# A change to a kernel

A Trainium2 kernel in raw Bass. Each change is traced through the code before it is run; then its result is given, and at the end why.

## The inputs

From the reference program:

~~~python
D_MODEL = 1024
BATCH = 1
SEQ = 1024
DEPTH = 2
CHUNK = 64
N_META = 16
Q_BLOCK = 128
A_HEADS = 4
A_DH = 64
A_DV = 2 * A_DH
A_QK = A_HEADS * 2 * A_DH
A_W = A_HEADS * A_DV
B_HEADS = 8
B_DH = 64
B_W = B_HEADS * B_DH
EVEN_W = A_W + B_W
EVEN_SPLITS = (A_QK, A_QK, A_W, A_W, B_W, B_W, B_W, B_W)
EVEN_IN = 2 * A_QK + 2 * A_W + 4 * B_W
C_HEADS = 8
C_NOPE = 128
C_ROPE = 64
C_DV = 128
C_QK = C_NOPE + C_ROPE
Q_LORA = 512
KV_LORA = 256
C_W = C_HEADS * C_DV
ODD_SPLITS = (Q_LORA, KV_LORA, C_ROPE, C_W)
ODD_IN = Q_LORA + KV_LORA + C_ROPE + C_W
ROPE_THETA = 10000.0
LN_EPS = 1e-5
RMS_EPS = 1e-6
ALPHA = (2.0 * DEPTH) ** 0.25
BETA = (8.0 * DEPTH) ** -0.25
N_EVEN = (DEPTH + 1) // 2
N_ODD = DEPTH // 2
kernel_name = "hybrid_diff_stickbreak_mla_streaming"
_drawn_inputs = setup_inputs
def setup_inputs(seed: int = 0) -> dict:
    key = jax.random.key(seed)
    k = jax.random.split(key, 18)
    n = jax.random.normal
    f32 = jnp.float32
    return {
        "x": n(k[0], (BATCH, SEQ, D_MODEL), f32),
        "meta": n(k[1], (N_META, D_MODEL), f32),
        "ln_g": 1.0 + 0.02 * n(k[2], (DEPTH, D_MODEL), f32),
        "ln_b": 0.02 * n(k[3], (DEPTH, D_MODEL), f32),
        "ev_w_in": n(k[4], (N_EVEN, D_MODEL, EVEN_IN), f32) * D_MODEL ** -0.5,
        "ev_w_out": n(k[5], (N_EVEN, EVEN_W, D_MODEL), f32) * (EVEN_W ** -0.5 * BETA),
        "ev_lam_q1": 0.1 * n(k[6], (N_EVEN, A_DH), f32),
        "ev_lam_k1": 0.1 * n(k[7], (N_EVEN, A_DH), f32),
        "ev_lam_q2": 0.1 * n(k[8], (N_EVEN, A_DH), f32),
        "ev_lam_k2": 0.1 * n(k[9], (N_EVEN, A_DH), f32),
        "ev_subln": 1.0 + 0.02 * n(k[10], (N_EVEN, A_DV), f32),
        "od_w_in": n(k[11], (N_ODD, D_MODEL, ODD_IN), f32) * D_MODEL ** -0.5,
        "od_q_norm": 1.0 + 0.02 * n(k[12], (N_ODD, Q_LORA), f32),
        "od_w_uq": n(k[13], (N_ODD, Q_LORA, C_HEADS * C_QK), f32) * Q_LORA ** -0.5,
        "od_kv_norm": 1.0 + 0.02 * n(k[14], (N_ODD, KV_LORA), f32),
        "od_w_ukv": n(k[15], (N_ODD, KV_LORA, C_HEADS * (C_NOPE + C_DV)), f32) * KV_LORA ** -0.5,
        "od_w_out": n(k[16], (N_ODD, C_W, D_MODEL), f32) * (C_W ** -0.5 * BETA),
    }
def setup_inputs(seed=0):
    import zlib
    import numpy as np
    out = dict(_drawn_inputs(seed))
    spreads = {}
    factors = {'meta': 4.227,
     'ev_lam_q1': 64.0,
     'ev_lam_k1': 6.28,
     'ev_lam_q2': 4.479,
     'ev_lam_k2': 8.0,
     'ev_subln': 8.0,
     'od_q_norm': 8.0,
     'od_w_uq': 2.98,
     'od_kv_norm': 8.0}
    for name, (base, spread) in spreads.items():
        noise = np.random.default_rng([zlib.crc32(name.encode()), seed]).standard_normal(out[name].shape)
        drawn = base * np.exp(spread * noise) if base else spread * noise
        out[name] = jnp.asarray(drawn.astype(out[name].dtype))
    for name, factor in factors.items():
        out[name] = (out[name] * factor).astype(out[name].dtype)
    return out
~~~

## The kernel

This version passes the check below. Parts that the changes do not touch are left out, as marked.

~~~python
import concourse.bass as bass
from concourse import mybir
from collections import namedtuple
from contextlib import ExitStack
import math
import numpy as np
F32 = mybir.dt.float32
F32R = mybir.dt.float32r
BF16 = mybir.dt.bfloat16
ALU = mybir.AluOpType
ACT = mybir.ActivationFunctionType
AX_X = mybir.AxisListType.X
META, SEQ, D = 16, 1024, 1024
TOK = META + SEQ
KD = D // 128
CHUNK = 64
CHUNKS = [(0, 352), (352, 344), (696, 344)]
# ... lines 18 to 20 left out
A_UNITS, B_UNITS, HEADS = 4, 4, 8
UNITS = A_UNITS + B_UNITS
# ... lines 23 to 30 left out
QL_T, KVL_T = 4, 2
# ... lines 32 to 48 left out
def proj_cols(s):
    c0, w = CHUNKS[s[3]]
    return (META, w - META) if s[1] in ("g1", "qn", "qr") and s[3] == 0 else (c0, w)
# ... lines 52 to 64 left out
NO_HI = ("v0", "vn", "cq", "ckv")
# ... lines 66 to 83 left out
GROUPS, TSTEPS = make_groups()
# ... lines 85 to 92 left out
def chunk_of(i):
    q0, _ = query_cols(i)
    return next(c for c, (c0, w) in enumerate(CHUNKS) if q0 + 128 <= c0 + w)
# ... lines 96 to 98 left out
def queries(u, chunks):
    qn = proj("qn", u)[chunks]
# ... lines 101 to 142 left out
BEFORE, WITHIN = [before_attention(n) for n in range(2)], [in_attention(n) for n in range(2)]
PROJ = [s for s in BEFORE[0] + WITHIN[0] + BEFORE[1] + WITHIN[1] if s[0] == "P"]
TILES = [[s[1:3] for s in BEFORE[n] + WITHIN[n] if s[0] == "P" and s[1] != "rms0" and s[3] == 0] for n in range(2)]
O_STEPS = [("O", 0, b) for b in [META_Q] + list(range(NB))] + [("O", 1, b) for b in range(NB)]
# ... lines 147 to 149 left out
STATIONARY = WEIGHTS
# ... lines 151 to 158 left out
class Lines:
# ... lines 160 to 165 left out
    def put(self, engine, line, step, ns, after=(), tail=0, table=None):
        self.lines.setdefault((engine, line), []).append((step, ns, [k for k in after if k], tail, table))
# ... lines 168 to 177 left out
    def run(self):
        while True:
# ... lines 180 to 196 left out
            step, ns, _, tail, table = self.lines[engine, line].pop(0)
# ... lines 198 to 211 left out
def weave(layer):
    L = Lines(len(TURN_BANKS[layer]), "exp" if layer else None)
# ... lines 214 to 220 left out
        c0, w = CHUNKS[c]
# ... lines 222 to 231 left out
    def evacuated(s):
        return ("dve", s) if s in within else None
    for n, s in enumerate(s_steps):
        _, t, m, c = s
        g, i, slot = TSTEPS[t]
        _, kind, u, head, _ = GROUPS[g]
        chunks = score_chunks(i)
        w = chunks[c][1]
        after = [freed(s_steps[n - len(banks)])] if n >= len(banks) else []
        if m == 0 and c == 0 and head == 0:
            cq = chunk_of(i)
# ... lines 243 to 272 left out
    for g in groups:
        _, kind, u, head, blocks = GROUPS[g]
        turns = turns_of(blocks)
        for k, tiles in enumerate(turns):
# ... lines 277 to 287 left out
            step = ("T", g, k)
# ... lines 289 to 325 left out
        kind, u = WEIGHTS[n]
# ... lines 327 to 331 left out
            stored = [("sp", ("Y", unit_groups(layer, UNITS - 2)[-1]))]
# ... lines 333 to 341 left out
    for at, k in enumerate(WO_ORDER[layer]):
        gone = ("pe", within[-1]) if layer == 0 or k < QL_T else ("pe", ("P", "vn", HEADS - 1, 2)) if k < QL_T + KVL_T else None
        pre_x = unit_groups(0, UNITS - 2)[-1]
        pre_x = ("pe", ("X", pre_x, len(turns_of(GROUPS[pre_x][4])) - 1))
        if layer == 0 and k < EARLY_WO:
            gone = last_score(UNITS - 2, 2) if k < 2 else pre_x
        if layer and k >= QL_T + KVL_T:
            gone = last_score(HEADS - 4, 2)
        y_in = ("sp", ("LW", n0 + 1)) if layer and k < QL_T else None
# ... lines 351 to 357 left out
    if layer == 0:
        for k in range(3):
            v = ("VT", 0, 0, k)
            L.put("pe", "V", v, 330, [], 170)
# ... lines 362 to 367 stand in the diff
        before = [read(within[turn[s] - 2])] if turn[s] >= 2 else []
        ready = []
        end = []
        if kind == "rms0":
            L.put("pe", "p", s, 4 * pe_ns(w), before + [("act", ("SQ", u))], 170)
        else:
# ... lines 374 to 377 left out
            if kind in ("q0", "qn", "qr") and u >= 1:
                end = [last_score(u - 1, c)]
            if kind in ("v0", "vn") and u >= 1:
                end = [("pe", ("VT", layer, u - 1, 2))]
            steps = 3 * KT_OF[kind]
            for j in range(steps):
                L.put("pe", "p", s if j == steps - 1 else (*s, j), pe_ns(w),
                      (before + ready if j == 0 else []) + (end if j == steps - 1 else []), 170)
        a, d = {"k0": (700, 870), "q0": (700, 870), "g0": (360, 440), "g1": (360, 440), "rms0": (0, 580),
                "kn": (360, 440), "qn": (360, 440), "qr": (1450, 2700)}.get(kind, (0, 440))
        if kind not in NO_HI:
            wait = []
            if kind == "g0" and c == 0 and u >= 1:
                wait = [("dve", ("P", "rms0", u - 1, 2)) if u - 1 < A_UNITS else ("pool", ("Y", unit_groups(0, u - 1)[-1]))]
            if kind == "qr":
                older = [r for r in within[:turn[s]] if r[1] == "qr"]
                wait = [evacuated(older[-1])] if older else []
            table = {"g0": "exp" if u < A_UNITS else "sigmoid", "rms0": "log"}.get(kind)
            if kind == "rms0":
                L.put("act", "P", ("R", *s), 460, [("pe", s)], 100, "log")
                if c == 2:
                    L.put("act", "P", s, 950, [("act", ("R", *s))], 100, "exp")
# ... lines 400 to 409 stand in the diff
            old = unit_groups(layer, u - 2)[-1] if u >= 2 else None
# ... lines 411 to 420 left out
    o_ready = [("pool", ("V", WEIGHT_AT["y", O_AT[first_o]])), evacuated(within[-1])]
    split = [(WO_OWNER[layer][k], ("WO", layer, k)) for k in OUT_TILES[layer]]
    for n, o in enumerate(FILLS[layer]):
# ... lines 424 to 429 left out
        if layer:
            L.put("sp", "O", o, 200, [last_score(HEADS - 2, 2), ("pool", ("V", n0))], 5000)
# ... lines 432 to 449 left out
    for layer in range(2):
# ... lines 451 to 469 left out
ORDER = make_orders()
assert max(n for n, s in enumerate(ORDER["dve"]) if s[0] == "S" and kind_of(s[1]) == "A") < \
    ORDER["dve"].index(("C", FIRST_B))
WO_AT = {(n, k): [s for s in ORDER[WO_OWNER[n][k]] if s[0] == "WO"].index(("WO", n, k)) + 1
         for n in range(2) for k in range(KD)}
PTURN = {s: n for n, s in enumerate(PROJ)}
N_CONSTS = 6
SLOT = {s: n % 2 for n, s in enumerate(STATIONARY)}
TURN_BEFORE, TURN_BANK = {}, {}
_bank_turns = {}
for _s in PROJ:
    TURN_BANK[_s] = PTURN[_s] % 2
    TURN_BEFORE[_s] = _bank_turns.get(TURN_BANK[_s])
    _bank_turns[TURN_BANK[_s]] = PTURN[_s]
# ... lines 484 to 489 left out
Q_COPY = count_before(PROJ, lambda s: s[1] in ("q0", "qr"))
# ... lines 491 to 497 stand in the diff
    if _s[0] == "S":
# ... lines 499 to 503 left out
for _s in ORDER["act"]:
# ... lines 505 to 509 left out
for _s in ORDER["pe"]:
# ... lines 511 to 539 left out
GATED = {g: n + 1 for n, g in enumerate(g for g in B_GROUPS if GROUPS[g][3] == 1)}
# ... lines 541 to 544 left out
STORES = [s for s in ORDER["sp"] if s[0] in ("F", "Y")]
STORE_AT = {s: n for n, s in enumerate(STORES)}
LAT_SUMS = [(kind, c, j) for kind, c in LAT_NORMS for j in range(LAT_TILES[kind])]
LAT_SQ_AT = {s: n for n, s in enumerate(LAT_SUMS)}
# ... lines 549 to 554 stand in the diff
                 qnorm, kvnorm, dist, masks, rope, out):
    yd = nc.dram_tensor("y_scratch", (2, UNITS, 128, TOK), F32, kind="Internal").ap()
    gd = nc.dram_tensor("gate_scratch", (HEADS, 128, TOK), F32, kind="Internal").ap()
    hd = nc.dram_tensor("h1_scratch", (SEQ, D), F32, kind="Internal").ap()
    ctx = ExitStack()
    with ctx:
# ... lines 561 to 628 left out
        kpe = sb("kpe", [128, TOK], F32R, st)
        rtmp = sb("rtmp", [128, 2, 352], F32, st)
        kpe2 = sb("kpe2", [128, TOK], F32R, st)
        lsq = rtmp
# ... lines 633 to 642 left out
        lat = {"ncq": (0, QL_T, 1), "nckv": (QL_T, KVL_T, 1 + QL_T)}
# ... lines 644 to 647 left out
        def weights_of(layer, rows, g, slot, a, b):
            if layer == 0:
                return pb[rows, g % 2, slot, a:b]
# ... lines 651 to 657 stand in the diff
            y_done y_half y_evac ln_stats ln_root h_ready h_half h_last h_stored_0 h_stored_1
            act_step dve_step pool_step""".split()
        S = {n: sem(n) for n in names}
        def raw_out(layer, k):
            return pre[k // 2][:, k % 2, :] if layer == 0 and k < EARLY_WO else woraw[:, 1, k, 0:D]
        def lat_bank(kind, c):
            return bank[(2 if kind == "ncq" else 5) + c]
# ... lines 665 to 699 left out
        LAST0 = last_turn("g0", UNITS - 1)
        LAST1 = last_turn("qn", HEADS - 1)
# ... lines 702 to 707 left out
        def _(sp):
# ... lines 709 to 725 left out
            def out_weight(layer, k):
                if layer == 0 and k == 0:
                    sp.wait_ge(S["s_done"], S_CHUNK[GROUP_STEPS[unit_groups(0, UNITS - 2)[-1]][-1], 0, 2] + 1)
# ... lines 729 to 733 left out
                if layer and k == QL_T:
                    sp.wait_ge(S["proj_done"], last_turn("vn", HEADS - 1) + 1)
                if k == (0 if layer else EARLY_WO):
                    sp.wait_ge(S["proj_done"], (LAST1 if layer else LAST0) + 1)
# ... lines 738 to 740 left out
            for n, (k0, kn, c0, w) in enumerate(X_PIECES):
# ... lines 742 to 750 left out
            for s in ORDER["sp"]:
# ... lines 752 to 755 left out
                if s[0] == "P":
                    if s == ("P", "cq", 0, 0):
                        sp.wait_ge(S["tr_lo"], T_TURN[("O", 0, NB - 1), 1] + 1)
# ... lines 759 to 765 stand in the diff
                        u = s[1]
                        sp.wait_ge(S["unit_done"], u + 1)
# ... lines 768 to 777 left out
                if s[0] == "L":
                    if s[1] == 0:
                        all_arrived(sp, "g_stored", HEADS)
                    else:
                        sp.wait_ge(S["o_evac"], unit_groups(1, s[1] - 1)[-1] + 1)
                    sp.dma_start(gate1[:, META:TOK], gd[s[1], :, META:TOK]).then_inc(S["g_loaded"], 16)
# ... lines 784 to 790 stand in the diff
                    sp.dma_start(g_, lng[layer:layer + 1, :].to_broadcast([128, D])).then_inc(S["lnp_in"], 16)
                    sp.dma_start(b_, lnb[layer:layer + 1, :].to_broadcast([128, D])).then_inc(S["lnp_in"], 16)
                if s[0] == "O":
# ... lines 794 to 801 left out
                    elif layer:
                        sp.wait_ge(S["s_done"], S_CHUNK[GROUP_STEPS[unit_groups(1, HEADS - 2)[-1]][-1], 0, 2] + 1)
# ... lines 804 to 811 left out
        def _(pool):
            step = [0]
# ... lines 814 to 827 left out
            def split_weights(upto):
                while split_[0] <= min(upto, len(WEIGHTS) - 1):
# ... lines 830 to 833 left out
                    if i >= 2:
                        before = STATIONARY[i - 2]
                        if before[0] == "y":
                            pool.wait_ge(S["y_done"], before[1] + 1)
                        else:
                            pool.wait_ge(S["proj_done"], last_turn(*before) + 1)
# ... lines 840 to 865 left out
            def clear_meta_values(layer):
                if layer == 0:
                    pool.wait_ge(S["x_split"], len(X_PIECES))
                else:
                    pool.wait_ge(S["proj_done"], last_turn("g1", HEADS - 1) + 1)
# ... lines 871 to 901 left out
            def copy_queries(s):
# ... lines 903 to 909 stand in the diff
                        to, from_ = qst[64:128, m, :, cc], qst[0:64, m, :, cc]
                    elif m == 0:
                        to, from_ = qpe[64:128, m, 0, cc], qpe[0:64, m, 0, cc]
                    else:
                        to, from_ = qpe[0:64, m, 0, cc], qpe[64:128, m, 0, cc]
# ... lines 915 to 917 left out
                ins.then_inc(S["q_copied"], 1)
                pool.wait_ge(S["q_copied"], Q_COPY[s])
            def hide_keys():
# ... lines 921 to 926 left out
                    ins = nc.gpsimd.tensor_scalar(to[:, :, half, :], one_row, MASKED * half, 1.0, ALU.mult, ALU.mult)
# ... lines 928 to 934 stand in the diff
                if u > A_UNITS + 1:
# ... lines 936 to 946 left out
            def gate_group(g):
# ... lines 948 to 954 stand in the diff
                gated[0] = GATED[g]
# ... lines 956 to 961 left out
            for s in ORDER["pool"]:
                if s == ("P", "v0", 0, 0):
                    clear_meta_values(0)
                if s == ("P", "kpe", 0, 0):
                    hide_keys()
                if s[0] == "W":
                    split_weights(s[1])
                    if s[1] == WEIGHT_AT["qn", 0]:
                        clear_meta_values(1)
                if s[0] == "P" and s[1] in ("q0", "qr"):
                    copy_queries(s)
                if s[0] == "LM" and s[3] == LAT_TILES[s[1]] - 2:
                    (t0, nt, _), (c0, w) = lat[s[1]], CHUNKS[s[2]]
                    tiles, cc = slice(t0, t0 + nt), slice(c0, c0 + w)
                    pool.wait_ge(S["lat_norm"], LAT_NORM_AT[s[1:3]] + 1)
                    split(big[:, 0, tiles, cc], big[:, 1, tiles, cc], lraw[:, tiles, cc]).then_inc(S["lat_split"], 1)
# ... lines 978 to 1018 left out
        def v_parts(s, part):
# ... lines 1020 to 1024 left out
            cuts = [(slice(0, META), 0, 1), (slice(0, 128), 1, 3)] if k == 0 else [(slice(0, 128), 0, 3)]
# ... lines 1026 to 1031 left out
        def _(act):
            A = nc.scalar.activation
            def split_x():
                for n, (k0, kn, c0, w) in enumerate(X_PIECES):
                    if n == len(X_PIECES) - 2:
                        evacuate(PROJ[0])
                    act.wait_ge(S[f"x_in_{n}"], 16)
                    ks = slice(k0, k0 + kn)
                    A(big[:, 0, ks, c0:c0 + w], xin[:, ks, c0:c0 + w], ACT.Copy).then_inc(S["x_hi"], 1)
            def square(kind, c, j):
# ... lines 1042 to 1049 stand in the diff
                    act.wait_ge(S["lat_add"], LAT_ADD_AT[before, c_, LAT_TILES[before] - 1] + 1)
                if g and j == 1:
                    act.wait_ge(S["lat_sum"], g)
                if j > 1:
                    act.wait_ge(S["lat_add"], LAT_ADD_AT[kind, c, j - 1] + 1)
                A(lsq[:, (g + min(j, 1)) % 2, 0:w], lraw[:, t0 + j, c0:c0 + w], ACT.Square).then_inc(S["lat_sq"], 1)
            def root(kind, c):
                src = lat_bank(kind, c)[:, 0:CHUNKS[c][1]]
                act.wait_ge(S["lat_sum"], LAT_NORM_AT[kind, c] + 1)
                A(src, src, ACT.Sqrt, bias=eps[:, 0:1], scale=1.0 / (128 * lat[kind][1])).then_inc(S["lat_root"], 1)
            def evacuate(s):
                _, kind, u, c = s
                if kind in NO_HI + ("rms0",):
                    return
                turn = PTURN[s]
                c0, w = proj_cols(s)
                cc = slice(c0, c0 + w)
                src = bank[TURN_BANK[s]]
                act.wait_ge(S["proj_done"], turn + 1)
                if kind == "k0":
                    for m in range(2):
                        ins = A(kst[0:64, u % 2, m, cc], src[64 * m:64 * m + 64, 0:w], ACT.Copy)
                elif kind == "q0":
                    for m in range(2):
                        ins = A(qst[0:64, m, 0, cc], src[64 * m:64 * m + 64, 0:w], ACT.Copy, scale=q_scale(u))
# ... lines 1075 to 1081 stand in the diff
                        ins = A(gate[:, cc], src[:, 0:w], ACT.Tanh, scale=0.5)
                    else:
                        ins = A(gate[:, cc], src[:, 0:w], ACT.Sigmoid)
                elif kind == "g1":
                    if c == 0 and u >= 2:
                        arrived(act, "g_stored", u - 2)
# ... lines 1088 to 1097 stand in the diff
                elif kind == "kn":
                    ins = A(kh[:, u % 2, 0, cc], src[:, 0:w], ACT.Copy)
                elif kind == "qn":
                    ins = A(qh[:, 0, cc], src[:, 0:w], ACT.Copy)
                ins.then_inc(S["proj_hi"], 1)
            def mean_log(s):
                _, _, u, c = s
                c0, w = CHUNKS[c]
                act.wait_ge(S["proj_done"], PTURN[s] + 1)
                A(sq[:, c0:c0 + w], bank[TURN_BANK[s]][:, 0:w], ACT.Ln, bias=eps[:, 0:1], scale=1.0 / 128)\
                    .then_inc(S["rms_log"], 1)
            def inverse_root(u):
                act.wait_ge(S["rms_log"], len(CHUNKS) * (u + 1))
                A(sq[:, :], sq[:, :], ACT.Exp, scale=-0.5).then_inc(S["rms_inverse"], 1)
            def out_weight(layer, k):
                act.wait_ge(S[f"wo_in_{k}"], 16 * (layer + 1))
                if layer == 0 and k == 0:
                    act.wait_ge(S["proj_done"], LAST0 + 1)
# ... lines 1116 to 1160 left out
            def turned_weights(g, k):
                R = bufs(GROUPS[g][0])["ring"]
# ... lines 1163 to 1167 left out
                A(R[0:rows, r % NRING, 0, 0:w], bank[T_BANK[t]][0:rows, 0:w], ACT.Copy).then_inc(S["tr_hi"], 1)
# ... lines 1169 to 1255 left out
        def _(dve):
            V = nc.vector
            step = [0]
            def then(ins):
                step[0] += 1
                ins.then_inc(S["dve_step"], 1)
                dve.wait_ge(S["dve_step"], step[0])
            def constants():
                dve.wait_ge(S["consts"], 16 * N_CONSTS)
                for j in range(2):
                    then(V.tensor_tensor_reduce(out=lamv[:, 2 * j, :], in0=lamv[:, 2 * j, :], in1=lamv[:, 2 * j + 1, :],
                                                scale=1.0, scalar=0.0, op0=ALU.mult, op1=ALU.add,
                                                accum_out=small[:, 62 + j:63 + j]))
                then(V.tensor_scalar(rmsg[:, 0:1], rmsg[:, 0:1], 0.5 * (1.0 - LAM_INIT), None, ALU.mult))
                V.tensor_scalar(rmsg[:, 7:8], rmsg[:, 0:1], 0.0, None, ALU.mult).then_inc(S["lam_exp"], 1)
            def negative_lambda():
                dve.wait_ge(S["act_step"], 1)
                then(V.tensor_tensor(small[:, 58:59], small[:, 61:62], small[:, 60:61], ALU.subtract))
                then(V.tensor_scalar(small[:, 59:60], small[:, 58:59], -LAM_INIT, None, ALU.add))
            def split_x():
                for n, (k0, kn, c0, w) in enumerate(X_PIECES):
                    if n == len(X_PIECES) - 2:
                        evacuate(PROJ[0])
                    dve.wait_ge(S["x_hi"], n + 1)
                    ks = slice(k0, k0 + kn)
                    V.tensor_tensor(big[:, 1, ks, c0:c0 + w], xin[:, ks, c0:c0 + w], lo_hi(big[:, 0, ks, c0:c0 + w]),
                                    ALU.subtract).then_inc(S["x_split"], 1)
# ... lines 1283 to 1291 stand in the diff
                c0, w = proj_cols(s)
                cc = slice(c0, c0 + w)
# ... lines 1294 to 1300 stand in the diff
                        ins = V.tensor_tensor(kst[64:128, u % 2, m, cc], src[64 * m:64 * m + 64, 0:w],
                                              lo_hi(kst[0:64, u % 2, m, cc]), ALU.subtract)
                elif kind == "q0":
                    for m in range(2):
                        ins = V.scalar_tensor_tensor(
                            out=qst[0:64, m, 1, cc], in0=src[64 * m:64 * m + 64, 0:w],
                            scalar=q_scale(u), in1=lo_hi(qst[0:64, m, 0, cc]), op0=ALU.mult, op1=ALU.subtract)
                elif kind in ("v0", "vn"):
                    ins = V.tensor_copy((vt1 if kind == "vn" else vt)[:, cc], src[:, 0:w])
                elif kind == "g0" and u < A_UNITS:
                    ins = V.scalar_tensor_tensor(out=gate[:, cc], in0=gate[:, cc], scalar=1.0, in1=src[:, 0:w],
                                                 op0=ALU.add, op1=ALU.mult)
                elif kind == "g0":
                    ins = V.tensor_tensor(gate[:, cc], src[:, 0:w], gate[:, cc], ALU.mult)
# ... lines 1315 to 1321 stand in the diff
                    if (kind, u, c) == ("cq", 1, 0):
                        all_arrived(dve, "h_stored", NB)
# ... lines 1324 to 1334 stand in the diff
                    then(last)
                    for h in range(2):
                        rows = slice(64 * h, 64 * h + 64)
                        ins = V.tensor_tensor(qpe[0:64, h, 1, cc], rtmp[rows, 1, 0:w], lo_hi(qpe[rows, h, 0, cc]),
                                              ALU.subtract)
                elif kind == "kn":
                    ins = V.tensor_tensor(kh[:, u % 2, 1, cc], src[:, 0:w], lo_hi(kh[:, u % 2, 0, cc]), ALU.subtract)
# ... lines 1342 to 1347 stand in the diff
                if j > 1:
                    dve.wait_ge(S["lat_add"], LAT_ADD_AT[kind, c, j - 1] + 1)
                V.tensor_tensor(lsq[:, g % 2, 0:w], lsq[:, g % 2, 0:w], lsq[:, (g + 1) % 2, 0:w], ALU.add)\
                    .then_inc(S["lat_add"], 1)
            def invert_root(kind, c):
                src = lat_bank(kind, c)[:, 0:CHUNKS[c][1]]
                dve.wait_ge(S["lat_root"], LAT_NORM_AT[kind, c] + 1)
                step[0] += 1
                V.reciprocal(src, src).then_inc(S["dve_step"], 1)
            def normalise(kind, c, k):
                t0, nt, _ = lat[kind]
                c0, w = CHUNKS[c]
                dve.wait_ge(S["dve_step"], step[0])
# ... lines 1361 to 1364 left out
                if k == nt - 2:
                    ins.then_inc(S["lat_norm"], 1)
# ... lines 1367 to 1371 left out
            def scores(t, m, c):
# ... lines 1373 to 1385 left out
                if kind == "A":
# ... lines 1387 to 1389 left out
                    V.tensor_tensor_reduce(out=tb[0:rows, t % 2, m, c0:c0 + w], in0=src,
                                           in1=distt[0:rows, d0 + c0:d0 + c0 + w], scale=1.0, scalar=-3.0e38,
                                           op0=ALU.add, op1=ALU.max, accum_out=mx).then_inc(S["s_free_dve"], 1)
# ... lines 1393 to 1395 left out
            def maxima(t, m):
# ... lines 1397 to 1405 left out
                else:
                    dve.wait_ge(S["dve_step"], step[0])
# ... lines 1408 to 1415 left out
            def weights(t):
# ... lines 1417 to 1421 left out
                P = weights_of(layer, slice(0, rows), g, slot, 0, n)
# ... lines 1423 to 1425 left out
                if kind == "A":
# ... lines 1427 to 1430 left out
                    V.scalar_tensor_tensor(out=P[:, 0:n], in0=tb[0:rows, t % 2, 1, 0:n], scalar=st_(14, 15), in1=P[:, 0:n],
                                           op0=ALU.mult, op1=ALU.add).then_inc(S["p_ready_dve"], 1)
# ... lines 1433 to 1447 left out
            def turned_weights(g, k):
                R = bufs(GROUPS[g][0])["ring"]
# ... lines 1450 to 1452 left out
                V.tensor_tensor(R[0:rows, r % NRING, 1, 0:w], bank[T_BANK[t]][0:rows, 0:w],
                                lo_hi(R[0:rows, r % NRING, 0, 0:w]), ALU.subtract).then_inc(S["tr_lo"], 1)
            def output(g):
# ... lines 1456 to 1467 left out
                if kind == "B":
                    n = STORE_AT["Y", g - 9 - head] + 2 if u == UNITS - 1 else STORE_AT["Y", g + 1 - head]
# ... lines 1470 to 1472 left out
                    rows = slice(DH * head, DH * head + DH)
                    dve.wait_ge(S["o_tmp"], B_GROUPS.index(g) + 1)
                    for i in blocks:
                        q0, rows_ = query_cols(i)
                        at = slice(q0 - c0, q0 - c0 + (META if i == META_Q else 128))
                        last = 0 if i == META_Q else i + 1
                        ins = V.scalar_tensor_tensor(out=O[rows, c0 + at.start:c0 + at.stop], in0=PO[0:64, at],
                                                     scalar=vlast[:, u % 2, head, last:last + 1], in1=otmp[:, at],
                                                     op0=ALU.add, op1=ALU.add)
# ... lines 1482 to 1486 left out
            def out_weight(layer, k):
                dve.wait_ge(S["wo_hi"], KD * layer + WO_ORDER[layer].index(k) + 1)
                V.tensor_tensor(wok[:, 1, k, :], raw_out(layer, k), lo_hi(wok[:, 0, k, :]), ALU.subtract)\
# ... lines 1490 to 1496 stand in the diff
                _, layer, b = s
# ... lines 1498 to 1506 left out
                if n - (NB + 1) * layer >= 2:
                    before = O_STEPS[n - 2]
                    if before[2] != META_Q:
                        arrived(dve, "h_stored", NB * layer + before[2])
                    if layer == 0:
                        dve.wait_ge(S["tr_done"], T_TURN[before, 1] + 1)
                def add_half(half):
                    hs = slice(512 * half, 512 * half + 512)
                    return V.scalar_tensor_tensor(out=rs[0:rows, n % 2, hs], in0=xr[0:rows, n % 2, hs], scalar=ALPHA,
                                                  in1=out_bank(n, half)[0:rows, :], op0=ALU.mult, op1=ALU.add)
# ... lines 1517 to 1532 left out
            def norm_block(s):
# ... lines 1534 to 1540 left out
                then(V.scalar_tensor_tensor(out=rs[0:rows, n % 2, :], in0=rs[0:rows, n % 2, :],
# ... lines 1542 to 1544 left out
                then(V.reciprocal(small[0:rows, o + 15:o + 16], small[0:rows, o + 14:o + 15]))
                cuts = (0, D // 2, D) if n == 2 * NB else (0, D)
                for a, b in zip(cuts, cuts[1:]):
                    V.scalar_tensor_tensor(out=rs[0:rows, n % 2, a:b], in0=rs[0:rows, n % 2, a:b],
                                           scalar=small[0:rows, o + 15:o + 16], in1=lg[0:rows, 1, a:b],
                                           op0=ALU.mult, op1=ALU.add).then_inc(S["h_ready" if b == D else "h_half"], 1)
# ... lines 1551 to 1557 left out
                                    bank[T_BANK[t]][:, :].rearrange("p (j c) -> p j c", j=4)[:, :, 0:w],
                                    lo_hi(h1t[:, 0, 4 * k:4 * k + 4, c0:c0 + w]), ALU.subtract).then_inc(S["tr_lo"], 1)
# ... lines 1560 to 1565 stand in the diff
                        constants()
                    if s == ("P", "v0", 0, 0):
# ... lines 1568 to 1601 left out
        def _(pe):
# ... lines 1603 to 1607 left out
            def bank_free(s):
                if TURN_BEFORE[s] is not None:
                    before = PROJ[TURN_BEFORE[s]]
                    if before[1] == "rms0":
                        pe.wait_ge(S["rms_log"], RMS_COUNT[before])
# ... lines 1613 to 1619 stand in the diff
                kt = KT_OF[kind]
                c0, w = proj_cols(s)
# ... lines 1622 to 1624 left out
                if kind == "cq" and u == 0:
                    pe.wait_ge(S["tr_lo"], T_TURN[("O", 0, (c0 + w - 1 - META) // 128), 1] + 1)
                bank_free(s)
                if (kind, u, c) == ("cq", 0, 0):
                    pe.wait_ge(S["y_evac"], NB - 1)
                if (kind, u, c) == ("kn", 0, 0):
                    pe.wait_ge(S["lat_split"], 2 * len(CHUNKS))
                dst = bank[TURN_BANK[s]][:, 0:w]
                for k in range(kt):
                    if turn < len(CHUNKS) and (k, c0) in X_FIRST:
                        pe.wait_ge(S["x_split"], X_FIRST[k, c0] + 1)
                    for a, b in ((0, 0), (0, 1), (1, 0)):
# ... lines 1637 to 1639 left out
                        if last:
                            ins.then_inc(S["proj_done"], 1)
                        else:
                            yield
            def norm_sum(s):
                _, kind, u, c = s
                c0, w = CHUNKS[c]
                bank_free(s)
                pe.wait_ge(S["sq_done"], u + 1)
                mm(bank[TURN_BANK[s]][:, 0:w], ones[:, :], sq[:, c0:c0 + w], start=True, stop=True)\
                    .then_inc(S["proj_done"], 1)
            def latent_sum(kind, c):
                w = CHUNKS[c][1]
                pe.wait_ge(S["lat_add"], LAT_ADD_AT[kind, c, LAT_TILES[kind] - 1] + 1)
                mm(lat_bank(kind, c)[:, 0:w], ones[:, :], lsq[:, LAT_NORM_AT[kind, c] % 2, 0:w], start=True, stop=True)\
                    .then_inc(S["lat_sum"], 1)
            def turn_v(s):
# ... lines 1657 to 1659 left out
                    pe.wait_ge(S["consts"], 16 * N_CONSTS)
                if layer == 0 and u >= A_UNITS:
# ... lines 1662 to 1668 stand in the diff
                    pe.wait_ge(S["tr_lo"], T_BEFORE[t] + 1)
                for j, tile in enumerate(V_TILES[k]):
# ... lines 1671 to 1673 left out
            def scores(t, m, c):
# ... lines 1675 to 1677 left out
                chunks = score_chunks(i)
                c0, w = chunks[c]
# ... lines 1680 to 1686 stand in the diff
                    pe.wait_ge(S["s_free_" + S_OWNER[S_BEFORE[b]]], S_FREED[S_BEFORE[b]])
                dst = bank[S_BANK[b]][:, 0:w]
                qc = slice(q0, q0 + 128)
                if kind == "C":
# ... lines 1691 to 1693 left out
                    prods += [(qpe[:, u % 2, a, qc], (kpe, kpe2)[a][:, c0:c0 + w]) for a in (0, 1)]
# ... lines 1695 to 1697 left out
                for k, (l, r) in enumerate(prods):
                    ins = mm(dst, l, r, start=(k == 0), stop=(k == len(prods) - 1))
                ins.then_inc(S["s_done"], 1)
            def turn_weights(g, k):
                layer, kind, u, head, blocks = GROUPS[g]
                t = T_TURN[g, k]
                if k == 0:
                    for slot, t_ in enumerate(GROUP_STEPS[g]):
# ... lines 1706 to 1721 left out
            def product(g, k):
# ... lines 1723 to 1732 left out
                for part in (0, 1):
# ... lines 1734 to 1736 left out
                    for tile in turns[k]:
# ... lines 1738 to 1745 left out
                        for j, l in enumerate(prods):
# ... lines 1747 to 1751 left out
            def out_block(s):
                _, layer, b = s[:3]
                n = O_AT[s[:3]]
                pe.wait_ge(S["w_ready"], WEIGHT_AT["y", n] + 1)
# ... lines 1756 to 1762 stand in the diff
                        pe.wait_ge(S["s_free_" + S_OWNER[x_]], S_FREED[x_])
                tiles = OUT_TILES[layer]
# ... lines 1765 to 1780 left out
            def turn_h(s):
# ... lines 1782 to 1785 left out
                if b == META_Q:
                    pe.wait_ge(S["y_gated"], GATED[unit_groups(0, UNITS - 1)[-1]])
# ... lines 1788 to 1891 left out
~~~

## The check

Each version is built for the chip and then run in the instruction-level simulator with its race detector on. The run must end, and the outputs must be finite and agree with the reference within bounds. A version can fail by a data race, a semaphore race, a deadlock, NaN or inf, wrong values, a read of memory that it has not written, or a refusal by the build. The simulator fills memory that was never written with NaN and refuses most reads of bytes that still belong to an earlier tile. The race detector takes semaphore waits and drains, with what follows from them, as order. Queue order serves between TensorE's matmuls and transposes, except in the row-tile case below; on another engine it does not order a compute instruction's write after an earlier compute instruction's read, whatever the distance. It also counts as data races, when nothing orders them, two engines on one PSUM bank and 32-partition quadrant, reads included; two matmuls from different row tiles of one tiling mode into one bank and quadrant; and two Pool instructions in which different Q7 cores both read or both write the same 16 partitions, the cores being counted from each operand's start partition. A wait on an engine's compute instruction covers its earlier compute instructions. Most reads of SBUF or PSUM bytes last written under another tensor's name are refused, padding included.

## Change 1, to the kernel above

~~~diff
--- before.py
+++ after.py
@@ -362,6 +362,7 @@
             L.put_turned(v, ("act", "T", v, 430, [("pe", v)], 100), ("dve", "T", v, 480, [("act", v)], 90))
     first_o = O_STEPS[layer * (NB + 1)]
     turn = {s: n for n, s in enumerate(within)}
+    held = []
     for s in within:
         _, kind, u, c = s
         c0, w = CHUNKS[c]
@@ -400,10 +401,15 @@
             else:
                 L.put("act", "P", s, a, [("pe", s)] + wait, 100, table)
         if kind == "qr":
-            L.put("dve", "P", ("R", *s), 450, [("act", s)], 90)
-            d -= 450
-        L.put("dve", "P", s, d, [("pe" if kind in NO_HI + ("rms0",) else "act", s),
-                                 evacuated(("P", "g0", u, c)) if kind == "rms0" else None], 90)
+            L.put("dve", "P", ("R", *s), 1450, [("act", s)], 90)
+            d -= 1450
+        wait = [("pe" if kind in NO_HI + ("rms0",) else "act", s),
+                                 evacuated(("P", "g0", u, c)) if kind == "rms0" else None]
+        held = [(s, d, wait)] + held
+        if kind != "qr":
+            for step in held:
+                L.put("dve", "P", *step, 90)
+            held = []
         if kind in ("q0", "qr"):
             L.put("pool", "Q", s, 1400 if kind == "q0" else 900, [("dve", s)], 70)
         if kind in ("v0", "vn") and c == 2:
@@ -491,7 +497,7 @@
 ROTATED = count_before(PROJ, lambda s: s[1] in ("kpe", "qr"))
 HI_COUNT = count_before(PROJ, lambda s: s[1] not in NO_HI + ("rms0",))
 RMS_COUNT = count_before(PROJ, lambda s: s[1] == "rms0")
-ROTATES = [PTURN[s] for s in PROJ if s[1] in ("kpe", "qr")]
+ROTATES = [s for s in PROJ if s[1] in ("kpe", "qr")]
 S_CHUNK = {}
 S_OWNER = []
 for _s in ORDER["pe"]:
@@ -549,6 +555,9 @@
 LAT_ADD_AT = {s: n for n, s in enumerate(s for s in LAT_SUMS if s[2])}
 def q_scale(u):
     return SCALE64 / SLOPES[u] if u < A_UNITS else 1.0
+EVAC_AT = {s: n + 1 for n, s in enumerate(s for s in ORDER["dve"] if s[0] == "P")}
+def last_evac(kind, u):
+    return EVAC_AT["P", kind, u, len(CHUNKS) - 1]
 def last_turn(kind, u):
     return PTURN[("P", kind, u, len(CHUNKS) - 1)]
 def trunk_kernel(nc, ht, x, meta, w0, wo0, w1, wuq_n, wuq_r, wukv, wo1, lng, lnb, lam, subln,
@@ -651,7 +660,7 @@
             return pb1[rows, g % 2, PB_COLS[0] * slot + a:PB_COLS[0] * slot + b]
         names = """consts const_pool x_in_0 x_in_1 x_in_2 x_in_3 x_in_4 x_in_5 x_in_6 x_in_7 x_hi x_split
             w_raw_0 w_raw_1 w_ready y_split wo_hi wo_split_pool wo_split_dve
-            wo_in_0 wo_in_1 wo_in_2 wo_in_3 wo_in_4 wo_in_5 wo_in_6 wo_in_7 proj_done proj_hi proj_evac proj_read rms_log rms_inverse q_copied lat_sq lat_add lat_sum lat_root lat_norm lat_split
+            wo_in_0 wo_in_1 wo_in_2 wo_in_3 wo_in_4 wo_in_5 wo_in_6 wo_in_7 proj_done proj_hi proj_evac proj_read rotated rms_log rms_inverse q_copied lat_sq lat_add lat_sum lat_root lat_norm lat_split
             s_done s_free_dve s_free_act max_ready exp_done inverted v_cleared v_stepped y_gated p_ready_dve p_ready_pool
             tr_done tr_hi tr_lo pv_done o_tmp o_evac sq_done unit_done y_stored_0 y_stored_1
             g_stored_0 g_stored_1 g_loaded lam_exp rope_in hide_rows lnp_in res_in_0 res_in_1
@@ -759,7 +768,7 @@
                         all_arrived(sp, "h_stored", NB)
                         sp.dma_start(ropet[:, :, :], rope).then_inc(S["rope_in"], 16)
                     if s[1] == "g1" and s[3] == len(CHUNKS) - 1:
-                        sp.wait_ge(S["proj_evac"], PTURN[s] + 1)
+                        sp.wait_ge(S["proj_evac"], EVAC_AT[s])
                         sp.dma_start(gd[s[2], :, META:TOK], gtmp[:, s[2] % 2, META:TOK]).then_inc(slot("g_stored", s[2]), 16)
                 if s in STORE_AT:
                     if s[0] == "F":
@@ -784,7 +793,7 @@
                 if s[0] == "O" and O_AT[s] in (0, NB + 1):
                     layer = s[1]
                     if layer:
-                        sp.wait_ge(S["proj_evac"], PTURN["P", "qr", HEADS - 2, 2] + 1)
+                        sp.wait_ge(S["proj_evac"], EVAC_AT["P", "qr", HEADS - 2, 2])
                     else:
                         sp.wait_ge(S["p_ready_dve"], P_COUNT[FIRST_C - 1])
                     g_, b_ = (lngb1 if layer else lngb)[:, 0, :], (lngb1 if layer else lngb)[:, 1, :]
@@ -903,7 +912,7 @@
                 _, kind, u, c = s
                 c0, w = proj_cols(s)
                 cc = slice(c0, c0 + w)
-                pool.wait_ge(S["proj_evac"], PTURN[s] + 1)
+                pool.wait_ge(S["proj_evac"], EVAC_AT[s])
                 settled()
                 for m in range(2):
                     if kind == "q0":
@@ -928,7 +937,7 @@
                 ins.then_inc(S["hide_rows"], 1)
                 pool.wait_ge(S["hide_rows"], 1)
             def step_values(u):
-                pool.wait_ge(S["proj_evac"], last_turn("v0", u) + 1)
+                pool.wait_ge(S["proj_evac"], last_evac("v0", u))
                 if u < A_UNITS + 2:
                     pool.wait_ge(S["unit_done"], u - 1)
                 pool.wait_ge(S["tr_done"], T_TURN["VT", 0, u - 1, 2] + 1)
@@ -948,7 +957,7 @@
                 _, _, u, _, blocks = GROUPS[g]
                 c0, w = group_cols(g)
                 for i in blocks:
-                    pool.wait_ge(S["proj_evac"], PTURN["P", "g0", u, chunk_of(i)] + 1)
+                    pool.wait_ge(S["proj_evac"], EVAC_AT["P", "g0", u, chunk_of(i)])
                 pool.wait_ge(S["o_evac"], g + 1)
                 nc.gpsimd.tensor_tensor(ot[:, c0:c0 + w], ot[:, c0:c0 + w], gate[:, c0:c0 + w], ALU.mult)\
                     .then_inc(S["y_gated"], 1)
@@ -1042,8 +1051,8 @@
                 t0, nt, _ = lat[kind]
                 c0, w = CHUNKS[c]
                 if c == 0 and j == 0:
-                    act.wait_ge(S["proj_evac"], last_turn(*(("cq", QL_T - 1) if kind == "ncq" else ("ckv", KVL_T - 1))) + 1)
-                    act.wait_ge(S["proj_evac"], last_turn("kpe", 0) + 1)
+                    act.wait_ge(S["proj_evac"], last_evac(*(("cq", QL_T - 1) if kind == "ncq" else ("ckv", KVL_T - 1))))
+                    act.wait_ge(S["proj_evac"], last_evac("kpe", 0))
                 g = LAT_NORM_AT[kind, c]
                 if g and j == 0:
                     before, c_ = LAT_NORMS[g - 1]
@@ -1075,7 +1084,7 @@
                 elif kind == "g0":
                     if c == 0 and u >= 1:
                         if u - 1 < A_UNITS:
-                            act.wait_ge(S["proj_evac"], last_turn("rms0", u - 1) + 1)
+                            act.wait_ge(S["proj_evac"], last_evac("rms0", u - 1))
                         else:
                             act.wait_ge(S["y_gated"], GATED[unit_groups(0, u - 1)[-1]])
                     if u < A_UNITS:
@@ -1088,10 +1097,10 @@
                     ins = A(gtmp[:, u % 2, cc], src[:, 0:w], ACT.Sigmoid)
                 elif kind in ("kpe", "qr"):
                     if s == ("P", "qr", 0, 0):
-                        act.wait_ge(S["proj_evac"], turn)
+                        act.wait_ge(S["proj_evac"], EVAC_AT[PROJ[turn - 1]])
                         act.wait_ge(S["lat_sum"], len(LAT_NORMS))
                     elif ROTATED[s] > 1:
-                        act.wait_ge(S["proj_evac"], ROTATES[ROTATED[s] - 2] + 1)
+                        act.wait_ge(S["rotated"], ROTATED[s] - 1)
                     for z in range(4):
                         a = 32 * (z ^ 1)
                         ins = A(rtmp[32 * z:32 * z + 32, 0, 0:w], src[a:a + 32, 0:w], ACT.Copy)
@@ -1283,9 +1292,11 @@
             def rotate(s, cc, w):
                 src = bank[TURN_BANK[s]][:, 0:w]
                 dve.wait_ge(S["rope_in"], 16)
+                if ROTATED[s] > 1:
+                    dve.wait_ge(S["proj_evac"], EVAC_AT[ROTATES[ROTATED[s] - 2]])
                 V.tensor_tensor(rtmp[:, 1, 0:w], src, ropet[:, 0, cc], ALU.mult).then_inc(S["proj_read"], 1)
                 then(V.tensor_tensor(rtmp[:, 0, 0:w], rtmp[:, 0, 0:w], ropet[:, 1, cc], ALU.mult))
-                then(V.tensor_tensor(rtmp[:, 1, 0:w], rtmp[:, 0, 0:w], rtmp[:, 1, 0:w], ALU.add))
+                V.tensor_tensor(rtmp[:, 1, 0:w], rtmp[:, 0, 0:w], rtmp[:, 1, 0:w], ALU.add).then_inc(S["rotated"], 1)
             def evacuate(s):
                 _, kind, u, c = s
                 turn = PTURN[s]
@@ -1294,7 +1305,7 @@
                 src = bank[TURN_BANK[s]]
                 if kind in NO_HI + ("rms0",):
                     dve.wait_ge(S["proj_done"], turn + 1)
-                else:
+                elif kind != "qr":
                     dve.wait_ge(S["proj_hi"], HI_COUNT[s])
                 if kind == "k0":
                     for m in range(2):
@@ -1315,7 +1326,7 @@
                 elif kind == "g1":
                     ins = V.tensor_tensor(gtmp[:, u % 2, cc], src[:, 0:w], gtmp[:, u % 2, cc], ALU.mult)
                 elif kind == "rms0":
-                    dve.wait_ge(S["proj_evac"], PTURN["P", "g0", u, c] + 1)
+                    dve.wait_ge(S["proj_evac"], EVAC_AT["P", "g0", u, c])
                     ins = V.scalar_tensor_tensor(out=ot[:, cc], in0=ot[:, cc], scalar=rmsg[:, 0:1], in1=gate[:, cc],
                                                  op0=ALU.mult, op1=ALU.mult)
                 elif kind in ("cq", "ckv"):
@@ -1324,11 +1335,12 @@
                     ins = V.tensor_copy(lraw[:, u + (QL_T if kind == "ckv" else 0), cc], src[:, 0:w])
                 elif kind == "kpe":
                     rotate(s, cc, w)
+                    dve.wait_ge(S["rotated"], ROTATED[s])
                     then(V.tensor_copy(kpe[:, cc], rtmp[:, 1, 0:w]))
                     then(V.tensor_copy(kpe2[0:64, cc], rtmp[0:64, 1, 0:w]))
                     ins = V.tensor_tensor(kpe[64:128, cc], rtmp[64:128, 1, 0:w], lo_hi(kpe[64:128, cc]), ALU.subtract)
                 elif kind == "qr":
-                    rotate(s, cc, w)
+                    dve.wait_ge(S["rotated"], ROTATED[s])
                     for h in range(2):
                         rows = slice(64 * h, 64 * h + 64)
                         last = V.tensor_copy(qpe[rows, h, 0, cc], rtmp[rows, 1, 0:w])
@@ -1342,6 +1354,10 @@
                 elif kind == "qn":
                     ins = V.tensor_tensor(qh[:, 1, cc], src[:, 0:w], lo_hi(qh[:, 0, cc]), ALU.subtract)
                 ins.then_inc(S["proj_evac"], 1)
+            def rotate_queries(s):
+                c0, w = proj_cols(s)
+                dve.wait_ge(S["proj_hi"], HI_COUNT[s])
+                rotate(s, slice(c0, c0 + w), w)
             def add_square(kind, c, j):
                 g, w = LAT_NORM_AT[kind, c], CHUNKS[c][1]
                 dve.wait_ge(S["lat_sq"], LAT_SQ_AT[kind, c, j] + 1)
@@ -1490,7 +1506,7 @@
                     .then_inc(S["wo_split_dve"], 1)
             def gated(s):
                 u = s[1]
-                dve.wait_ge(S["proj_evac"], last_turn("rms0", u) + 1)
+                dve.wait_ge(S["proj_evac"], last_evac("rms0", u))
                 dve.wait_ge(S["rms_inverse"], u + 1)
                 V.tensor_tensor(ot[:, :], ot[:, :], sq[:, :], ALU.mult).then_inc(S["unit_done"], 1)
             def add_block(s):
@@ -1560,6 +1576,8 @@
             split_x()
             last = None
             for s in ORDER["dve"]:
+                if s[0] == "R":
+                    rotate_queries(s[1:])
                 if s[0] == "P" and s != PROJ[0]:
                     evacuate(s)
                     if s == ("P", "k0", 0, 1):
@@ -1613,7 +1631,7 @@
                     elif before[1] in ("kpe", "qr"):
                         pe.wait_ge(S["proj_read"], ROTATED[before])
                     else:
-                        pe.wait_ge(S["proj_evac"], TURN_BEFORE[s] + 1)
+                        pe.wait_ge(S["proj_evac"], EVAC_AT[before])
             def project(s):
                 _, kind, u, c = s
                 turn = PTURN[s]
@@ -1662,7 +1680,7 @@
                     pe.wait_ge(S["v_stepped"], u - A_UNITS + 1)
                     v = sq
                 else:
-                    pe.wait_ge(S["proj_evac"], last_turn("vn" if layer else "v0", u) + 1)
+                    pe.wait_ge(S["proj_evac"], last_evac("vn" if layer else "v0", u))
                     v = bufs(layer)["vt"]
                 t = T_TURN[s]
                 if T_BEFORE[t] is not None:
@@ -1680,7 +1698,7 @@
                 if m == 0 and c == 0 and head == 0:
                     cq = chunk_of(i)
                     if layer:
-                        pe.wait_ge(S["proj_evac"], PTURN["P", "qn", u, cq] + 1)
+                        pe.wait_ge(S["proj_evac"], EVAC_AT["P", "qn", u, cq])
                     pe.wait_ge(S["q_copied"], Q_COPY["P", "qr" if layer else "q0", u - u % 2 if layer else u, cq])
                 b = S_CHUNK[t, m, c]
                 if S_BEFORE[b] is not None:
@@ -1756,7 +1774,7 @@
                 if n > (NB + 1) * layer + 1:
                     pe.wait_ge(S["y_evac"], n - 1)
                 elif n in (0, NB + 1):
-                    pe.wait_ge(S["proj_evac"], (LAST1 if layer else LAST0) + 1)
+                    pe.wait_ge(S["proj_evac"], last_evac("qn", HEADS - 1) if layer else last_evac("g0", UNITS - 1))
                 else:
                     for b_ in (-1, -2, -3):
                         x_ = len(S_OWNER) + b_ if layer else S_CHUNK[FIRST_C, 0, 0] + b_
~~~

### Trace

1. Hunks in order.
- Weave: DVE step `("R", *s)` is priced 1450 and the `qr` evacuation is held until the next non-`qr` step.
- `ROTATES` holds steps instead of turns.
- `EVAC_AT` and `last_evac` number the `proj_evac` increments by DVE order.
- Semaphore `rotated` is added.
- SP, Pool, ACT, DVE and PE waits on `proj_evac` move from `PTURN + 1` to `EVAC_AT`.
- The ACT `kpe`/`qr` wait becomes `rotated`.
- `rotate` gains a wait, and its last op increments `rotated`.
- `evacuate` of `qr` loses its rotation and its `proj_hi` wait.
- `rotate_queries` is added, called for `R` steps in the DVE loop.
- PE `bank_free`, `turn_v`, `scores` and `out_block` are renumbered.

2. Held list by hand. With qr0, qn0, qr1, qn1: at qr0 the DVE gets R(qr0) and held = [qr0]. At qn0 held = [qn0, qr0], so the DVE line is R(qr0), qn0, qr0. Then come R(qr1), qn1, qr1. With qn before qr: qn0, R(qr0), qn1, qr0, R(qr1), qn2, qr1. Both are usable. Two `qr` in a row would give R0, R1, x, qr1, qr0, and R1 would wait on an evacuation behind it on the same queue. `queries` continues in left-out lines. It starts with `qn = proj("qn", u)[chunks]` and is cut by chunk, which suggests interleaving, but the rest is not printed. `LAST1` is a `qn` turn and `HEADS - 1` is odd, so the last held item appears to be flushed by a `qn`.

3. Arguments: `L.put("dve", "P", *step, 90)` expands to step, ns, after, tail, matching `put`. `put` filters `None`. The remaining time is 2700 - 1450 = 1250, positive. For layer 0 every kind flushes at once, so that part is as before.

4. Step shape: `("R", *("P","qr",u,c))` is `("R","P","qr",u,c)`, and `rotate_queries(s[1:])` gets the P tuple. `PTURN`, `HI_COUNT` and `ROTATED` accept it. `EVAC_AT` counts only `s[0] == "P"`, so R is not counted, and every P evacuation increments `proj_evac` once. PROJ[0] is evacuated in `split_x`, ahead of the loop, where it would count 1 if it is the first P.

5. `rtmp[:, 0]`: can ACT overwrite it too early? Except at the first rotation and at `("P", "qr", 0, 0)`, ACT writes it for rotation n after `act.wait_ge(S["rotated"], ROTATED[s] - 1)`. Take n = 2: the wait is for 1, raised by the add that last reads half 0 of rotation 1. The earlier in-place multiply has completed through `then`. The last rotation waits in the same way. That access is ordered.

6. `rtmp[:, 1]`: the held evacuation still reads it when the next rotation writes. `rotate` has `dve.wait_ge(S["proj_evac"], EVAC_AT[ROTATES[ROTATED[s] - 2]])`. For n = 2 this is the evacuation of rotation 1, whose last op carries the increment and so covers the earlier copies. `rtmp[:, 1]` is read by the evacuation after `wait_ge(rotated, ROTATED[s])`, which covers the add. For `qr` 0,0 the predecessor is `kpe` c2. Is there a self-wait? Only if that evacuation sits behind R in the queue, the case left open in step 2.

7. `lsq = rtmp`: the first square waits `last_evac("kpe", 0)`, so the `kpe` readers are done. At `qr` 0,0 ACT waits `lat_sum` for all norms plus `EVAC_AT[PROJ[turn - 1]]`. The DVE rotation waits `proj_hi` of that copy, so it inherits PE's last read of `lsq`. No open access remains there.

8. PSUM: ACT copies from the bank, increments `proj_hi`, and `rotate_queries` waits `HI_COUNT[s]`. The first DVE multiply reads the bank and increments `proj_read`. PE, two turns later, waits `proj_read >= ROTATED[before]`. Evacuation of `qr` no longer reads `src`, so dropping its `proj_hi` wait exposes nothing. Turns other than `rms0`, `kpe` and `qr` use `EVAC_AT[before]`, which is that evacuation itself.

9. Waits that relied on turn monotony: a `proj_evac` value no longer implies a held `qr`. The `qr` consumers are Pool's copy, waiting `EVAC_AT[s]`; PE scores, waiting `Q_COPY["P", "qr", ...]`; and SP's table load, waiting `EVAC_AT["P", "qr", HEADS - 2, 2]`, after the last rotation reading `ropet`. `out_block` waits `last_evac("qn", HEADS - 1)`, long after the last `qr`. `g1` storage waits its own step. Each names its own producer.

10. `qpe` overwrite: the old readers on PE are scores of the preceding units. The weave places `last_score(u - 1, c)` at the end of the projection. Evacuation still follows `rotated`, `proj_hi` and `proj_done`, and now occurs later than before. The write gains no new overlap.

11. Cycle through PE: qr c is held behind the next projection x. If x is the `qn` of the same unit, it needs scores of unit u - 1 only, and those need older `qr` copies. If x is a `kn` or `vn` of the next unit, the modelled end waits are none, the last score of the unit two before x's, or a VT of an earlier unit. None needs the held qr. `Lines.run` orders steps with the same dependences, including the stricter `evacuated(older[-1])` for ACT, so a cycle would tend to appear there.

12. Steps outside the weave: `evacuated` returns None unless `s in within`, so part of the projections are in `BEFORE[1]`. `queries(u, chunks)` may place `qr` 0,0 there. Its evacuation now waits `rotated`, which only an R step raises. If the left-out DVE order for BEFORE has no R, DVE would stop for ever. The old loop did nothing for R, so nothing printed proves that one is emitted. Those lines are left out and cannot be decided. This is the largest open risk.

13. Operands: no new access shapes appear. `rotate` keeps its old operands, both SBUF inputs start at partition 0, and one added semaphore fits the 256 that the Trainium skill's overview states.

14. Correction to step 4: if `("P",...)` of PROJ[0] were not first in the DVE order, its number would be off. PROJ[0] is a layer 0 `BEFORE` step, so it heads the projections, and the printed loop skips it there with `s != PROJ[0]`, which shows that it is present.

15. Weighing: every printed buffer, bank and count closes. The riskiest new access is the next rotation's write of `rtmp[:, 1]`, closed by the wait on `EVAC_AT[ROTATES[ROTATED[s] - 2]]`. What remains is a hang if `qr` steps before attention lack an R, or if two `qr` are adjacent, both in lines not shown. The forecast is a pass, with deadlock as the main alternative.

Verdict before the run: it passes the check (chance of passing: 60 in 100).

### Result

The version passed the check. It also gave the right result on a Trainium2 chip.

## Why change 1 passed

A near version failed with a data race:

~~~text
RaceCondition: Single-core race (core 0)
WRITE(rtmp) without proper synchronization with prior op READ(rtmp) which is DVE instruction #1175, but this WRITE is only synchronized with DVE instructions through #1174.
Prior Instruction I-6370 : DVE TensorTensor wait:S[dve_step]>=108 out=[dt.float32r@kpe_set+66560:[[1040, 64], [1, 352]]] in=[dt.float32@rtmp_set+45408:[[704, 64], [1, 352]], dt.float32@kpe_set+66560:[[1040, 64], [1, 352]]] op=AluOpType.subtract  update:S[proj_evac]++1
[cut]
~~~

From that version to this one:

~~~diff
--- before.py
+++ after.py
@@ -498,4 +498,5 @@
 HI_COUNT = count_before(PROJ, lambda s: s[1] not in NO_HI + ("rms0",))
 RMS_COUNT = count_before(PROJ, lambda s: s[1] == "rms0")
+ROTATES = [s for s in PROJ if s[1] in ("kpe", "qr")]
 S_CHUNK = {}
 S_OWNER = []
@@ -1292,4 +1293,6 @@
                 src = bank[TURN_BANK[s]][:, 0:w]
                 dve.wait_ge(S["rope_in"], 16)
+                if ROTATED[s] > 1:
+                    dve.wait_ge(S["proj_evac"], EVAC_AT[ROTATES[ROTATED[s] - 2]])
                 V.tensor_tensor(rtmp[:, 1, 0:w], src, ropet[:, 0, cc], ALU.mult).then_inc(S["proj_read"], 1)
                 then(V.tensor_tensor(rtmp[:, 0, 0:w], rtmp[:, 0, 0:w], ropet[:, 1, cc], ALU.mult))
~~~

The place most easily broken is `rtmp[:, 1]`. The check states that queue order on an engine other than TensorE does not order a write after an earlier read. The rotation's first multiply writes that half while the previous evacuation may still read it.

In the unchanged kernel the protection ran through ACT. Its copy waited for `proj_evac` of the previous rotation, and DVE then waited `proj_hi`. The change makes ACT wait only for `rotated` (except at `("P", "qr", 0, 0)`, where it still waits for `proj_evac`), and the add raises `rotated` before the evacuation reads the half. In this version `dve.wait_ge(S["proj_evac"], EVAC_AT[ROTATES[ROTATED[s] - 2]])` closes the gap.

The near version lacks that wait. Its message names the read, #1175 (I-6370): the `kpe[64:128, cc]` subtract, with `update:S[proj_evac]++1`. The write is covered only through #1174. The read's own wait, `S[dve_step]>=108`, matches the preceding `then(...)` copy into `kpe2`. The subtract increments `proj_evac` instead, and nothing ahead of the write waited for that increment. The message does not name the writer; likely it is the next `rotate`'s multiply into `rtmp[:, 1, 0:w]`. The added wait covers exactly that increment.

The half written by ACT is safe with `rotated`, because the add is its last reader.

The trace in hindsight. Step 6 decided it: it found the reuse of `rtmp[:, 1]` and the wait that the near version lacks. Steps 5 and 7 close half 0 and the `lsq` alias correctly.

Step 12 is false where it says `rotated` is one "which only an R step raises". `rotate` raises it, and the `kpe` evacuation calls `rotate` too. A `qr`'s own count does need its R step.

Steps 2, 10 and 12 rested on left-out lines, and the claim in step 2 that a `qn` flushes the last held item was a guess. The pass settles that the schedule used neither hangs for a missing R nor places a rotation ahead of an evacuation it waits on.

To carry over. When a DVE step is split and a cross-engine wait is moved to an earlier increment, list each later write of the scratch buffer and check that some wait covers the last read of the same half, since DVE queue order does not serve for a write after a read.
